# A change to a kernel

A Trainium2 kernel in raw Bass. Each change is traced through the code before it is run; then its result is given, and at the end why.

## The inputs

From the reference program:

~~~python
D_MODEL = 1024
BATCH = 1
SEQ = 512
DEPTH = 1
D_CONV = D_MODEL
CONV_K = 3
HEAD_DIM = 64
N_HEADS = D_MODEL // HEAD_DIM
N_KV_HEADS = 4
GROUP = N_HEADS // N_KV_HEADS
D_ATTN = N_HEADS * HEAD_DIM
D_KV = N_KV_HEADS * HEAD_DIM
WINDOW = 128
BLOCK = 128
ROPE_THETA = 10000.0
D_FF = 2816
N_MOD = 9
EPS = 1e-6
ADA_INIT = 0.5
NEG_INF = -1e30
IN_SPLITS = [D_CONV, D_CONV, D_CONV, D_ATTN, D_KV, D_KV, D_MODEL, D_MODEL]
IN_OFFSETS = [int(o) for o in np.cumsum(IN_SPLITS)[:-1]]
D_IN = int(sum(IN_SPLITS))
MEM_LEN = 256
MIX_WIDTH = D_MODEL
HGRN_WIDTH = MIX_WIDTH // 2
MLSTM_WIDTH = MIX_WIDTH - HGRN_WIDTH
HGRN_HEADS = 4
HGRN_HEAD_DIM = HGRN_WIDTH // HGRN_HEADS
MLSTM_HEADS = 4
MLSTM_HEAD_DIM = MLSTM_WIDTH // MLSTM_HEADS
CONV_WIDTH = 5
XATTN_HEADS = 4
XATTN_HEAD_DIM = D_MODEL // XATTN_HEADS
D_FF_2 = 4 * D_MODEL
CHUNK = 64
NORM_EPS = 1e-6
MLSTM_FGATE_BIAS = 3.0
D_IN_2 = 5 * HGRN_WIDTH + 4 * MLSTM_WIDTH + 4 * MLSTM_HEADS
_drawn_inputs = setup_inputs
def setup_inputs(seed=0):
    out = dict(first_inputs(seed))
    for name, value in second_inputs(seed + 1).items():
        if name != "x":
            out[name + "_2"] = value
    return out
def setup_inputs(seed=0):
    import zlib
    import numpy as np
    out = dict(_drawn_inputs(seed))
    spreads = {}
    factors = {'g_ffn1': 5.853,
     'sinks': 8.0,
     'g_ffn2': 6.203,
     'norm_xattn_2': 8.0,
     'norm_mem_2': 7.83,
     'hgrn_norm_2': 2.776,
     'mlstm_conv_b_2': 8.0,
     'mlstm_norm_2': 3.161,
     'norm_mlp_2': 6.451}
    for name, (base, spread) in spreads.items():
        noise = np.random.default_rng([zlib.crc32(name.encode()), seed]).standard_normal(out[name].shape)
        drawn = base * np.exp(spread * noise) if base else spread * noise
        out[name] = __import__('jax').numpy.asarray(drawn.astype(out[name].dtype))
    for name, factor in factors.items():
        out[name] = (out[name] * factor).astype(out[name].dtype)
    return out
~~~

## The kernel

This version passes the check below. Parts that the changes do not touch are left out, as marked.

~~~python
import math
from contextlib import ExitStack
import numpy as np
import concourse.bass as bass
from concourse import mybir
ALU = mybir.AluOpType
ACT = mybir.ActivationFunctionType
AX_X = mybir.AxisListType.X
F32 = mybir.dt.float32
F32R = mybir.dt.float32r
U8 = mybir.dt.uint8
P = 128
S = 512
D = 1024
DC = D // P
NB = S // P
# ... lines 17 to 30 left out
MLP_PARTS = 4
SCORE_SCALE = HD ** -0.5
XATTN_SCALE = (D // NH2) ** -0.5
# ... lines 34 to 45 left out
V_GATE = V_FFN[1] + V_FFN_LEN
# ... lines 47 to 51 left out
V_MLP = V_XO + DC
V_END = V_MLP + 2 * MLP_PARTS * DC
# ... lines 54 to 78 left out
N_MEM, N_FFN1, N_MIX, N_FFN2, N_FINAL, N_XATTN, N_MLP, N_OUT, N_MIX2 = range(9)
GAIN = {N_FFN1: 0, N_MIX: 1, N_FFN2: 2, N_FINAL: 3, N_MIX2: 4, N_MEM: 5, N_XATTN: 6, N_MLP: 7, N_OUT: 8}
# ... lines 81 to 89 left out
CON, N_CON = columns(("ident", P), ("ones", P), ("rot", P), ("tri", 2 * P), ("win", 2 * P), ("sel", 8 * P))
SUM, NEG_MAX, SINK, DEN, RDEN, ROW_MAX = range(6)
def build(nc, x_in, mem_in, vec_in, con_in, rope_in, mask_in, w8_in, w6_in, out):
    with ExitStack() as ctx:
        def sb(name, shape, dt=F32):
            return ctx.enter_context(nc.sbuf_tensor(name, shape, dt))
        def sem(name):
            return ctx.enter_context(nc.semaphore(name))
        bank = [ctx.enter_context(nc.psum_tensor(f"bank{i}", [P, S], F32)) for i in range(8)]
        raw = [sb(f"raw{i}", [P, DC * P]) for i in range(4)]
        whi = [sb(f"whi{i}", [P, DC * P], F32R) for i in range(2)]
        wlo = [sb(f"wlo{i}", [P, DC * P], F32R) for i in range(2)]
        xT = sb("xT", [P, DC, S])
        hhi = sb("hhi", [P, DC, S], F32R)
        hlo = sb("hlo", [P, DC, S], F32R)
        ghi = sb("ghi", [P, DC, S], F32R)
        glo = sb("glo", [P, DC, S], F32R)
        mem_hi = ghi[:, 0:4, :].rearrange("p c (a t) -> p (c a) t", t=MEM)
        mem_lo = glo[:, 0:4, :].rearrange("p c (a t) -> p (c a) t", t=MEM)
# ... lines 109 to 115 left out
        eps_col = sb("eps_col", [P, 1])
# ... lines 117 to 124 left out
        square = [sb(f"square{i}", [P, S]) for i in range(2)]
        square_sum = sb("square_sum", [P, S])
        rstd = sb("rstd", [P, S])
# ... lines 128 to 172 left out
        ml_h = (gate_in[1][:], square_sum[:])
# ... lines 174 to 181 left out
        xv = place(2, D)
# ... lines 183 to 190 left out
        ones = con[:, CON["ones"]:CON["ones"] + P]
# ... lines 192 to 201 left out
        small_in, con_landed, mask_landed = sem("small_in"), sem("con_landed"), sem("mask_landed")
        rope_in_s = sem("rope_landed")
        x_landed = sem("x_landed")
        mem_landed = sem("mem_landed")
        xvT_done, xv_done, kv_out, kv_in = sem("xvT_done"), sem("xv_done"), sem("kv_out"), sem("kv_in")
        landed = [sem(f"landed{i}") for i in range(4)]
        w_hi = sem("w_hi")
        w_split = sem("w_split")
        unit_done = sem("unit_done")
        evac = [sem(f"evac{i}") for i in range(2)]
        ada_step = sem("ada_step")
        ada_done = sem("ada_done")
        cact_ready = sem("cact_ready")
        setup_v = sem("setup_v")
        setup_a = sem("setup_a")
        mods_done = sem("mods_done")
        sq_done, sq_added, sum_done = sem("sq_done"), sem("sq_added"), sem("sum_done")
        rstd_ln, rstd_done = sem("rstd_ln"), sem("rstd_done")
        normed_done, h_hi, h_ready = sem("normed_done"), sem("h_hi"), sem("h_ready")
        op_src, op_hi, op_ready = sem("op_src"), sem("op_hi"), sem("op_ready")
        rot_done, rope_mul, rope_done = sem("rot_done"), sem("rope_mul"), sem("rope_done")
        vT_done, vtok_done = sem("vT_done"), sem("vtok_done")
        conv_step, pad_done = sem("conv_step"), sem("pad_done")
        score_done, masked, row_max, neg_max = sem("score_done"), sem("masked"), sem("row_max"), sem("neg_max")
        sink_sum, exp_done, den_done, rden_done = sem("sink_sum"), sem("exp_done"), sem("den_done"), sem("rden_done")
        prob_done, turned, turned_out = sem("prob_done"), sem("turned"), sem("turned_out")
        pv_done, pv_out, x_half = sem("pv_done"), sem("pv_out"), sem("x_half")
        gated = sem("gated")
        gate_chain, acol_done = sem("gate_chain"), sem("acol_done")
        sig_done, fk_done = sem("sig_done"), sem("fk_done")
        lev_done, lev_taken, decay, sc_taken = sem("lev_done"), sem("lev_taken"), sem("decay"), sem("sc_taken")
        o2_done, hsq_done, hsum_done, hln_done, hrs_done, hnorm_t = (
            sem("o2_done"), sem("hsq_done"), sem("hsum_done"), sem("hln_done"), sem("hrs_done"), sem("hnorm_t"))
        tap_done, qk_done = sem("tap_done"), sem("qk_done")
        rows_exp, rows_out, neg_m_in, em_in = sem("rows_exp"), sem("rows_out"), sem("neg_m_in"), sem("em_in")
        pair_done, dm_done, s_exp, s_done = sem("pair_done"), sem("dm_done"), sem("s_exp"), sem("s_done")
        nd_done, abs_done, ml_step = sem("nd_done"), sem("abs_done"), sem("ml_step")
# ... lines 239 to 245 stand in the diff
                return eng.wait_ge(x_landed, 16)
            if n == N_MEM:
                return eng.wait_ge(mem_landed, 16)
            v = {N_MIX: V_MIX - DC, N_FFN2: V_WO, N_FINAL: V_GATE - DC, N_XATTN: V_WO2, N_MLP: V_XO,
                 N_OUT: V_END - DC}[n] + c
            eng.wait_ge(evac[v % 2], v // 2 + 1)
        def norm_src(n, c):
            return memT[:, c, :] if n == N_MEM else xT[:, c, :]
        def width(n):
            return MEM if n == N_MEM else S
        NORMED_AT = {N_MEM: 0, N_FFN1: 0, N_MIX: 8, N_FFN2: 16, N_FINAL: 24, N_XATTN: 32, N_MLP: 32, N_OUT: 32}
        def gain_col(n, c):
            return gscale[:, GAIN[n] * DC + c:GAIN[n] * DC + c + 1]
        H_AT = {N_MEM: 0, N_FFN1: 8, N_MIX: 16, N_FFN2: 24, N_MIX2: 32, N_XATTN: 40, N_MLP: 48}
# ... lines 260 to 293 left out
        def _(sp):
# ... lines 295 to 298 left out
            user = {raw_of(v): (w_split, v + 1) for v in range(V_END)}
# ... lines 300 to 311 left out
            for part, kc in enumerate(FF_PARTS):
# ... lines 313 to 317 left out
                with sp.Fori(1, kc // 2) as i:
                    for k in range(4):
                        sp.wait_ge(w_split, v0 + k - 1 + 4 * i)
# ... lines 321 to 328 left out
            def run(v0, v1, w0, kc=DC):
                for k in range(4):
                    load_at(raw_of(v0 + k), w0 + k, kc)
                if v1 - v0 >= 8:
                    with sp.Fori(1, (v1 - v0) // 4) as i:
                        for k in range(4):
                            sp.wait_ge(w_split, v0 + k - 3 + 4 * i)
# ... lines 336 to 342 left out
            run(V_XQ, V_END, kv0 + 2 * DC)
            sp.wait_ge(stored, 16 * DC)
        @block.gpsimd
        def _(pool):
# ... lines 347 to 349 left out
            pool.dma_start(xT[:], x_in).then_inc(x_landed, 16)
# ... lines 351 to 371 left out
            for n in range(N_OUT + 1):
# ... lines 373 to 387 left out
                for c in range(1, DC - 1):
                    pool.wait_ge(sq_done, DC * n + c + 1)
                    if c > 1:
                        pool.wait_ge(sq_added, (DC - 2) * n + c - 1)
                    nc.gpsimd.tensor_tensor(square_sum[:, 0:w], square_sum[:, 0:w], square[c % 2][:, 0:w],
                                            ALU.add).then_inc(sq_added, 1)
                    if n == N_FINAL:
# ... lines 395 to 397 left out
                        nc.gpsimd.tensor_tensor(fsq_sum, fsq_sum, fsq[c % 2], ALU.add).then_inc(fsq_added, 1)
        @block.scalar
        def _(act):
            nxt = [0]
            def split(v, dv=0, u=None, du=0):
# ... lines 403 to 405 left out
                if v >= 2 or not isinstance(dv, int):
                    act.wait_ge(unit_done, v - 1 + 4 * dv)
                nc.scalar.activation(whi[v % 2][:, 0:kc * P], raw[u % 4][:, 0:kc * P], ACT.Copy).then_inc(w_hi, 1)
            def split_next(v):
                if nxt[0] <= v + 1 < V_END:
                    split(v + 1)
                    nxt[0] = v + 2
            def norm_square(n, c):
# ... lines 414 to 417 left out
                if c > 2:
                    act.wait_ge(sq_added, (DC - 2) * n + c - 2)
                dst = square_sum if c == 0 else square[c % 2]
                nc.scalar.activation(dst[:, 0:w], norm_src(n, c), ACT.Square).then_inc(sq_done, 1)
            def norm_stats(n, start=0, second=None):
                w = width(n)
                if second is not None:
                    split(second)
                    nxt[0] = second + 1
                for c in range(start, DC):
                    norm_square(n, c)
                stats(n)
            def stats(n):
                root, src = (mem_rstd, bank[4][:, 0:MEM]) if n == N_MEM else (rstd[:], bank[4][:])
                act.wait_ge(sum_done, n + 1)
                if NORMED_AT[n] > 0:
                    act.wait_ge(normed_done, NORMED_AT[n])
                nc.scalar.activation(root, src, ACT.Ln, bias=eps_col[:, 0:1], scale=1.0 / D).then_inc(rstd_ln, 1)
                act.wait_ge(rstd_ln, n + 1)
                nc.scalar.activation(root, root, ACT.Exp, scale=-0.5).then_inc(rstd_done, 1)
            def scaled_hi(n, c):
                x_ready(act, n, c)
                scale = fin_mix[:, 0, c:c + 1] if n == N_FINAL else gain_col(n, c)
                nc.scalar.activation(h_out(n, c)[0], norm_src(n, c), ACT.Identity, bias=zero_col[:, 0:1],
                                     scale=scale).then_inc(h_hi, 1)
            def shifted_hi(n, c):
                act.wait_ge(normed_done, NORMED_AT[n] + c + 1)
                nc.scalar.activation(hhi[:, c, :], normed[c % 2][:], ACT.Identity, bias=shift(n, c)).then_inc(h_hi, 1)
# ... lines 446 to 448 left out
            def operand_hi(j, c):
                nc.scalar.activation(ghi[:, c, :], opnd[j % 2][:], ACT.Copy).then_inc(op_hi, 1)
            def evacuate(v, out_ap, func, bias=None, scale=1.0, n=S):
                b = bank[v % 2][:, 0:n]
                if bias is None:
                    nc.scalar.activation(out_ap, b, func, scale=scale).then_inc(evac[v % 2], 1)
                else:
                    nc.scalar.activation(out_ap, b, func, bias=bias, scale=scale).then_inc(evac[v % 2], 1)
            def swiglu(f):
                base, j0 = V_FFN[f], J_FFN[f]
                for part, kc in enumerate(FF_PARTS):
                    v0, j1 = base + 24 * part, j0 + 8 * part
                    def body(i, last):
                        ru = 2 if f == 0 else 1
                        for k in range(2):
# ... lines 464 to 472 left out
                            elif not last:
# ... lines 474 to 477 left out
                            if isinstance(i, int):
                                g = slice(2 * i + k, 2 * i + k + 1)
# ... lines 480 to 482 left out
                            nc.scalar.activation(ghi[:, g, :], opnd[k][:].unsqueeze(1), ACT.Copy).then_inc(op_hi, 1)
                    body(0, False)
                    with act.Fori(1, kc // 2 - 1) as i:
# ... lines 486 to 497 left out
            nc.scalar.activation(lbt[:, 1, :], lbt[:, 0, :], ACT.Exp).then_inc(setup_a, 1)
# ... lines 499 to 540 left out
            def step_exp(i, S_, n_keys_lo, sink):
                act.wait_ge(neg_max, i + 1)
                for hh in range(4):
                    ins = nc.scalar.activation(S_[i % 2][:, hh, n_keys_lo:], S_[i % 2][:, hh, n_keys_lo:], ACT.Exp,
                                               bias=stat[:, i % 2, NEG_MAX, hh:hh + 1],
# ... lines 546 to 594 left out
            for c in range(DC):
# ... lines 596 to 598 left out
                nc.scalar.activation(ghi[:, c, :], qT[:, c, :], ACT.Copy).then_inc(op_hi, 1)
# ... lines 600 to 609 left out
            norm_stats(N_FFN2, DC - 1, V_FFN[1] + 1)
# ... lines 611 to 616 left out
            nc.scalar.activation(rstd[:], bank[4][:], ACT.Ln, bias=eps2_col[:, 0:1], scale=1.0 / D).then_inc(fr_ln, 1)
            act.wait_ge(sum_done, N_FINAL + 1)
            nc.scalar.activation(square_sum[:], bank[5][:], ACT.Ln, bias=eps_col[:, 0:1],
                                 scale=1.0 / D).then_inc(rstd_ln, 1)
            act.wait_ge(fr_ln, 1)
            nc.scalar.activation(rstd[:], rstd[:], ACT.Exp, scale=-0.5).then_inc(fr_done, 1)
            act.wait_ge(rstd_ln, N_FINAL + 1)
            nc.scalar.activation(square_sum[:], square_sum[:], ACT.Exp, scale=-0.5).then_inc(rstd_done, 1)
# ... lines 625 to 628 left out
            nc.scalar.activation(row["z"][0:8, :], row["z"][0:8, :], ACT.Identity,
                                 bias=vcol("b_gate", 1, 8)).then_inc(gate_chain, 1)
            nc.scalar.activation(row["ig"][0:8, :], row["ig"][0:8, :], ACT.Identity,
                                 bias=vcol("b_gate", 0, 8)).then_inc(gate_chain, 1)
# ... lines 633 to 635 left out
            nc.scalar.activation(row["t"][0:8, :], row["t"][0:8, :], ACT.Exp, scale=-1.0).then_inc(gate_chain, 1)
            act.wait_ge(gate_chain, 4)
            nc.scalar.activation(row["t"][0:8, :], row["t"][0:8, :], ACT.Ln, bias=1.0).then_inc(gate_chain, 1)
# ... lines 639 to 649 left out
            def group_unit(v):
                if v < V_ML:
# ... lines 652 to 655 left out
                    if k in (1, 2):
                        f, kk, bnd = s[f"f{k - 1}"], s[f"k{k - 1}"], 4 * (k - 1) + h
                        nc.scalar.activation(kk, f, ACT.Sigmoid, bias=neg_b_in[:, col:col + 1],
                                             scale=-1.0).then_inc(sig_done, 1)
                        nc.scalar.activation(f, f, ACT.Sigmoid, bias=b_in(col)).then_inc(sig_done, 1)
                        act.wait_ge(sig_done, 4 * h + 2 * k - 1)
                        nc.scalar.activation(kk, kk, ACT.Identity, bias=zero_col[:, 0:1],
                                             scale=lbs[:, 1, bnd:bnd + 1]).then_inc(fk_done, 1)
                        act.wait_ge(sig_done, 4 * h + 2 * k)
                        nc.scalar.activation(f, f, ACT.Identity, bias=lbs[:, 0, bnd:bnd + 1],
                                             scale=lbs[:, 1, bnd:bnd + 1]).then_inc(unit_in, 1)
                    else:
                        dst, func = unit_dst(v), ACT.Identity if k == 3 else ACT.Silu
                        nc.scalar.activation(dst, dst, func, bias=b_in(col)).then_inc(unit_in, 1)
                else:
# ... lines 671 to 674 left out
                    nc.scalar.activation(dst, dst, func, bias=b_in(col)).then_inc(unit_in, 1)
# ... lines 676 to 678 left out
            def silu_qk(h, k):
                act.wait_ge(tap_done, 10 * h + 5 * k + 5)
                nc.scalar.activation(ml_qk[h % 2][k], ml_qk[h % 2][k], ACT.Silu,
                                     bias=vcol("mconv_b", 4 * k + h)).then_inc(qk_done, 1)
# ... lines 683 to 688 left out
            def decays(h):
# ... lines 690 to 692 left out
                for b in range(NB):
                    for dr in range(2):
                        t0, t1, at_ = s_range(dr, b)
                        bias = acol[:, dr, b, 4 * dr + h:4 * dr + h + 1]
                        d = at_ + b * P - t0
                        ins = nc.scalar.activation(sT[h % 2][:, d:d + P], ml_dm[:, dr, b * P:(b + 1) * P], ACT.Exp, bias=bias)
                        lo, hi = ((b + 1) * P, S) if dr == 0 else (0, b * P)
                        if lo < hi:
                            ins = nc.scalar.activation(sT[h % 2][:, at_ + lo - t0:at_ + hi - t0], neg_m[:, dr, lo:hi], ACT.Exp,
                                                       bias=bias)
                    ins.then_inc(s_exp, 1)
            def head_square(src):
                nc.scalar.activation(square[0][:], src, ACT.Square).then_inc(hsq_done, 1)
            def head_rstd(h):
                act.wait_ge(hsum_done, h + 1)
                nc.scalar.activation(square[1][:], bank[4][:], ACT.Ln, bias=eps_col[:, 0:1],
                                     scale=1.0 / P).then_inc(hln_done, 1)
                act.wait_ge(hln_done, h + 1)
                nc.scalar.activation(square[1][:], square[1][:], ACT.Exp, scale=-0.5).then_inc(hrs_done, 1)
            def head_hi(h):
                act.wait_ge(op_src, h + 1)
                nc.scalar.activation(ghi[:, h, :], opnd[h % 2][:], ACT.Copy).then_inc(op_hi, 1)
# ... lines 715 to 724 left out
            for h, units in unit_groups():
                for sl, v in enumerate(units):
# ... lines 727 to 734 left out
                    if sl == 1 and h == 0:
                        act.wait_ge(gate_chain, 14)
                        for r0 in (64, 96):
                            nc.scalar.activation(gate_rows[r0:r0 + 8, :], gate_rows[r0:r0 + 8, :], ACT.Exp).then_inc(rows_exp, 1)
# ... lines 739 to 805 left out
            for c in range(DC + 4):
# ... lines 807 to 815 left out
                if c >= 5 and c % 2 == 1:
                    act.wait_ge(pv_out, 16 + (c - 5) // 2 + 1)
                    for e in range(2):
                        nc.scalar.activation(ghi[:, c - 5 + e, :], xq[:, c - 5 + e, :], ACT.Copy).then_inc(op_hi, 1)
# ... lines 820 to 826 left out
            def mlp(i, last):
                for c in range(DC):
                    v = V_MLP + c
                    split(v + 1, 4 * i, raw_of(v + 1), 4 * i)
                    if c == 0 and isinstance(i, int) and i == 0:
                        stats(N_MLP)
                    act.wait_ge(evac[v % 2], v // 2 + 1 + 8 * i)
                    act.wait_ge(op_ready, J_MLP + c - 1 + DC * i)
                    nc.scalar.activation(opnd[c % 2][:], gate_in[c % 2][:], ACT.Square).then_inc(op_src, 1)
                    act.wait_ge(op_src, 8 + c + 1 + DC * i)
                    nc.scalar.activation(ghi[:, c, :], opnd[c % 2][:], ACT.Copy).then_inc(op_hi, 1)
                for c in range(DC):
                    v = V_MLP + DC + c
                    if c < DC - 1 or not last:
                        split(v + 1, 4 * i, raw_of(v + 1), 4 * i)
                    if last and c > 0:
                        norm_square(N_OUT, c - 1)
            mlp(0, False)
# ... lines 845 to 854 stand in the diff
            def split(v, dv=0):
                kc = chunks_of(v)
                u = raw_of(v)
                dve.wait_ge(w_hi, v + 1 + 4 * dv)
                nc.vector.tensor_tensor(wlo[v % 2][:, 0:kc * P], raw[u % 4][:, 0:kc * P],
                                        whi[v % 2][:, 0:kc * P].bitcast(F32), ALU.subtract).then_inc(w_split, 1)
            def split_next(v):
                if nxt[0] <= v + 1 < V_END:
                    split(v + 1)
                    nxt[0] = v + 2
            def stt(out_ap, in0, scalar, in1, op0, op1):
                return nc.vector.scalar_tensor_tensor(out=out_ap, in0=in0, scalar=scalar, in1=in1, op0=op0, op1=op1)
            def norm(n):
                dve.wait_ge(rstd_done, n + 1)
                for c in range(DC):
                    if n in H_AT:
                        if c >= 2:
                            shifted_lo(n, c - 2)
                        norm_scale(n, c)
                    else:
                        stt(xT[:, c, :], xT[:, c, :], gain_col(n, c), rstd[:], ALU.mult, ALU.mult).then_inc(normed_done, 1)
                if n in H_AT:
                    shifted_lo(n, DC - 2)
                    shifted_lo(n, DC - 1)
            def norm_scale(n, c):
                dve.wait_ge(h_ready, H_AT[n] + max(c - 1, 0))
                stt(normed[c % 2][:], xT[:, c, :], gain_col(n, c), rstd[:], ALU.mult, ALU.mult).then_inc(normed_done, 1)
            def shifted_lo(n, c):
                dve.wait_ge(h_hi, H_AT[n] + c + 1)
                stt(hlo[:, c, :], normed[c % 2][:], shift(n, c), hhi[:, c, :].bitcast(F32), ALU.add,
                    ALU.subtract).then_inc(h_ready, 1)
            def scaled_lo(n, c):
                scale = fin_mix[:, 0, c:c + 1] if n == N_FINAL else gain_col(n, c)
                dve.wait_ge(h_hi, H_AT[N_MIX2 if n == N_FINAL else n] + c + 1)
                hi, lo = h_out(n, c)
                stt(lo, norm_src(n, c), scale, hi.bitcast(F32), ALU.mult, ALU.subtract).then_inc(h_ready, 1)
            def operand_lo(j, c, src=None, bufs=None):
                hi, lo = bufs or (ghi, glo)
# ... lines 893 to 895 left out
            def residual(v, c, scale=None, dv=0):
                dve.wait_ge(unit_done, v + 1 + 4 * dv)
                if scale is None:
                    ins = nc.vector.tensor_tensor(xT[:, c, :], bank[v % 2][:], xT[:, c, :], ALU.add)
                else:
                    ins = stt(xT[:, c, :], bank[v % 2][:], scale, xT[:, c, :], ALU.mult, ALU.add)
                ins.then_inc(evac[v % 2], 1)
            def ada(a, da=0):
# ... lines 904 to 908 left out
                for c in range(DC):
# ... lines 910 to 912 left out
                    else:
                        dve.wait_ge(ada_step, DC * (a - ADA_HEAD_N) + c + DC * da)
                        ins = stt(acc, w, cact[:, c:c + 1], acc, ALU.mult, ALU.add)
                    ins.then_inc(ada_step, 1)
            def take_mods(a0, a1, upto=None):
                dve.wait_ge(ada_done, upto or a1)
                nc.vector.tensor_tensor(mods[:, a0:a1], bank[7][:, a0:a1], vec[:, VEC["b_ada"] + a0:VEC["b_ada"] + a1],
                                        ALU.add).then_inc(mods_done, 1)
            def swiglu(f):
                base, j0 = V_FFN[f], J_FFN[f]
                for part, kc in enumerate(FF_PARTS):
                    v0, j1 = base + 24 * part, j0 + 8 * part
                    def body(i, last):
                        for k in range(2):
# ... lines 927 to 933 left out
                            elif not last:
# ... lines 935 to 945 left out
                            if isinstance(i, int):
                                g = slice(2 * i + k, 2 * i + k + 1)
                            else:
                                g = bass.ds(2 * i + k, 1)
                            nc.vector.tensor_tensor(glo[:, g, :], opnd[k][:].unsqueeze(1), ghi[:, g, :].bitcast(F32),
                                                    ALU.subtract).then_inc(op_ready, 1)
                    body(0, False)
                    with dve.Fori(1, kc // 2 - 1) as i:
# ... lines 954 to 962 left out
                    for c in range(DC):
# ... lines 964 to 966 left out
                        residual(v + c, c, mod(2 if f == 0 else 8, c))
                        if f == 1 and part == 2:
# ... lines 969 to 971 left out
                            stt(fsq_sum if c == 0 else fsq[c % 2], xT[:, c, :], fin_mix[:, 1, c:c + 1], xT[:, c, :],
# ... lines 973 to 978 left out
            for t, val in ((zero_col, 0.0), (eps_col, EPS), (eps2_col, EPS * EPS)):
# ... lines 980 to 993 left out
            nc.vector.tensor_scalar(lbs[:, 1, :], lbs[:, 0, :], -1.0, 1.0, ALU.mult, ALU.add).then_inc(setup_v, 1)
# ... lines 995 to 1000 left out
            nc.vector.tensor_scalar(fin_mix[:, 1, :], fin_mix[:, 1, :], EPS, None, ALU.add).then_inc(setup_v, 1)
# ... lines 1002 to 1015 left out
            stt(gscale[:, 0:DC], mods[:, DC:2 * DC], 1.0, gain[:, 0:DC], ALU.add, ALU.mult).then_inc(mods_done, 1)
# ... lines 1017 to 1030 left out
            for n in (N_MIX, N_FFN2):
                k = SH[n] + 1
                g = slice(GAIN[n] * DC, (GAIN[n] + 1) * DC)
                stt(gscale[:, g], mods[:, k * DC:(k + 1) * DC], 1.0, gain[:, g], ALU.add, ALU.mult).then_inc(mods_done, 1)
# ... lines 1035 to 1038 left out
            nc.vector.tensor_tensor(level_mask[:], mask_f32[:, 0::2, :], mask_f32[:, 1::2, :], ALU.add).then_inc(pad_done, 1)
            nc.vector.tensor_scalar(tri, tri, BIG, -BIG, ALU.mult, ALU.add)
            split_next(V_MIX)
            norm(N_MIX)
# ... lines 1043 to 1046 left out
            for j in range(10):
# ... lines 1048 to 1059 left out
                nc.vector.tensor_tensor(dst, ra, rb, ALU.add).then_inc(rope_done, 1)
# ... lines 1061 to 1065 left out
            def softmax_first(i, S_, lo, sink, scale):
# ... lines 1067 to 1072 left out
                for a in range(2):
                    src = bank[2 + a][:].rearrange("p (h k) -> p h k", k=2 * P)[:, :, lo:]
                    dst = S_[p][:, 2 * a:2 * a + 2, lo:]
                    if sink:
                        mask = win[:, lo:].unsqueeze(1).to_broadcast([P, 2, 2 * P - lo])
                        stt(dst, src, scale, mask, ALU.mult, ALU.add).then_inc(masked, 1)
                    else:
                        nc.vector.tensor_scalar(dst, src, scale, None, ALU.mult).then_inc(masked, 1)
# ... lines 1081 to 1083 left out
                if sink:
                    g = i // 4
                    stt(stat[:, p, NEG_MAX, :], stat[:, p, ROW_MAX, :], -1.0, neg_sink[:, 4 * g:4 * g + 4], ALU.mult,
                        ALU.min).then_inc(neg_max, 1)
                    dve.wait_ge(neg_max, i + 1)
                    nc.vector.tensor_tensor(stat[:, p, SINK, :], stat[:, p, NEG_MAX, :],
                                            vec[:, VEC["sinks"] + 4 * g:VEC["sinks"] + 4 * g + 4],
                                            ALU.add).then_inc(sink_sum, 1)
# ... lines 1092 to 1094 left out
            def softmax_last(i, S_, lo, sink):
# ... lines 1096 to 1098 left out
                if sink:
                    nc.vector.tensor_tensor(stat[:, p, DEN, :], den, stat[:, p, SINK, :], ALU.add).then_inc(den_done, 1)
# ... lines 1101 to 1138 left out
            def gate_unit(v, base):
                c, k = divmod(v - base, 2)
                split_next(v)
                if k == 1:
# ... lines 1143 to 1147 left out
                    else:
# ... lines 1149 to 1151 left out
                        nc.vector.tensor_tensor(merged[:, c, :], merged[:, c, :], conv_out, ALU.add).then_inc(gated, 1)
# ... lines 1153 to 1180 left out
            def unit_evac(v):
# ... lines 1182 to 1186 left out
                nc.vector.tensor_tensor(unit_dst(v), bank[v % 2][:], rstd[:], ALU.mult).then_inc(evac[v % 2], 1)
            def x_final(c):
                dve.wait_ge(rstd_done, N_FINAL + 1)
                stt(xT[:, c, :], xT[:, c, :], gain_col(N_FINAL, c), square_sum[:], ALU.mult,
                    ALU.mult).then_inc(normed_done, 1)
            scaled_lo(N_FINAL, DC - 1)
            split_next(V_GATE)
            for dr in range(2):
                for t in "qk":
                    for cols in (slice(0, 2), slice(S + 2, S + 4)):
                        ins = nc.vector.memset(ml[dr][t][:, cols], 0.0)
# ... lines 1198 to 1201 left out
            nc.vector.tensor_tensor(R["z"], bank[2][0:8, :], rstd[0:8, :], ALU.mult)
            nc.vector.tensor_tensor(R["ig"], bank[V_GATE % 2][0:8, :], rstd[0:8, :], ALU.mult).then_inc(evac[V_GATE % 2], 1)
# ... lines 1204 to 1212 left out
            link(stt(R["lf"], R["z"], 0.0, R["t"], ALU.min, ALU.subtract))
            for dr in range(2):
# ... lines 1215 to 1219 left out
                link(nc.vector.tensor_tensor_scan(rev(R[f"cum{dr}"]), rev(R["lf"]), rev(R["lf"]), 0.0, ALU.add, ALU.bypass))
# ... lines 1221 to 1223 left out
                link(stt(gate_rows[64 + 32 * dr:72 + 32 * dr, :], R["t"], -1.0, R[f"cum{dr}"], ALU.mult, ALU.subtract))
            def head_out(h, src, gname, gate):
                dve.wait_ge(hrs_done, h + 1)
                stt(normed[0][:], src, vcol(gname, h % NH2), square[1][:], ALU.mult, ALU.mult).then_inc(hnorm_t, 1)
# ... lines 1228 to 1236 left out
            def update(s, m):
                f0, f1 = fsrc(s, 0, m), fsrc(s, 1, m)
                n, blk = S >> (m + 1), 1 << m
                if m < LEVELS:
                    for dr, f in enumerate((f0, f1)):
# ... lines 1242 to 1272 left out
            nc.vector.tensor_scalar(acol[:].rearrange("p a b c -> p (a b c)"), bank[3][:, 0:64], MLSTM_LOG_SCALE, None,
                                    ALU.add).then_inc(acol_done, 1)
            def tap(h, k, j):
# ... lines 1276 to 1282 left out
                else:
                    dve.wait_ge(tap_done, 10 * h + 5 * k + j)
                    ins = stt(dst, src, w, dst, ALU.mult, ALU.add)
                ins.then_inc(tap_done, 1)
            def taps(h, first, last):
                for i in range(first, last):
                    tap(h, *divmod(i, 5))
            def masked_rows(h):
# ... lines 1291 to 1293 left out
                for dr in range(2):
                    nc.vector.tensor_tensor(ml_dm[:, dr, :].rearrange("p (b t) -> p b t", t=P),
                                            neg_m[:, dr, :].rearrange("p (b t) -> p b t", t=P),
                                            tri[:, dr, :].unsqueeze(1).to_broadcast([P, NB, P]), ALU.add).then_inc(dm_done, 1)
# ... lines 1298 to 1305 left out
            def steps(h):
# ... lines 1307 to 1316 left out
                nc.vector.tensor_tensor(ml_h[0], ml_h[0], ml_h[1], ALU.add).then_inc(ml_step, 1)
# ... lines 1318 to 1320 left out
            for h, units in unit_groups():
                s = hg[h % 2]
                for sl, v in enumerate(units):
                    if sl == 0:
                        dve.wait_ge(fk_done, 2 * h + 2)
                        dve.wait_ge(unit_in, 5 * h + 3)
                        nc.vector.tensor_tensor(normed[1][:], s["k0"], s["k1"], ALU.add).then_inc(decay, 1)
# ... lines 1328 to 1400 left out
            for c in range(DC):
# ... lines 1402 to 1404 left out
                residual(V_WO2 + c, c)
# ... lines 1406 to 1410 left out
            for c in range(DC + 4):
                if c < DC:
# ... lines 1413 to 1416 left out
                    nc.vector.tensor_tensor(xq[:, c, :], bank[v % 2][:], rstd[:], ALU.mult).then_inc(evac[v % 2], 1)
# ... lines 1418 to 1426 left out
            for c in range(DC):
# ... lines 1428 to 1430 left out
                residual(V_XO + c, c)
            scaled_lo(N_MLP, DC - 1)
            def mlp(i, last):
                for c in range(DC):
                    v = V_MLP + c
                    split(v + 1, 4 * i)
                    dve.wait_ge(unit_done, v + 1 + 16 * i)
                    dve.wait_ge(op_src, 8 + c - 1 + DC * i)
                    if c == 0 and isinstance(i, int) and i == 0:
                        dve.wait_ge(rstd_done, N_MLP + 1)
                    stt(gate_in[c % 2][:], bank[v % 2][:], 0.0, rstd[:], ALU.max, ALU.mult).then_inc(evac[v % 2], 1)
                    dve.wait_ge(op_hi, J_MLP + c + 1 + DC * i)
                    nc.vector.tensor_tensor(glo[:, c, :], opnd[c % 2][:], ghi[:, c, :].bitcast(F32),
                                            ALU.subtract).then_inc(op_ready, 1)
                for c in range(DC):
# ... lines 1446 to 1457 stand in the diff
                kc = chunks_of(v)
                hi, lo = src
                pe.wait_ge(w_split, v + 1 + 4 * dv)
                if v >= 2 or not isinstance(dv, int):
                    pe.wait_ge(evac[v % 2], v // 2 + 2 * dv)
                wh, wl = whi[v % 2], wlo[v % 2]
                dst = bank[v % 2][:, 0:n]
                for c in range(kc):
                    if first is not None:
                        pe.wait_ge(first[0], first[1] + c + 1)
                    ws = slice(c * P, (c + 1) * P)
                    nc.tensor.matmul(dst, wh[:, ws], hi[:, c, :], start=c == 0, stop=False)
                    nc.tensor.matmul(dst, wh[:, ws], lo[:, c, :], start=False, stop=False)
                    ins = nc.tensor.matmul(dst, wl[:, ws], hi[:, c, :], start=False, stop=c == kc - 1)
                ins.then_inc(unit_done, 1)
            def unit_pair(v, src, first):
                hi, lo = src
                pe.wait_ge(w_split, v + 2)
# ... lines 1476 to 1478 left out
                for k in range(DC + 2):
                    for u, c in ((v, k), (v + 1, k - 2)):
# ... lines 1481 to 1484 left out
                        ws = slice(c * P, (c + 1) * P)
                        wh, wl, dst = whi[u % 2], wlo[u % 2], bank[u % 2]
                        nc.tensor.matmul(dst[:], wh[:, ws], hi[:, c, :], start=c == 0, stop=False)
                        nc.tensor.matmul(dst[:], wh[:, ws], lo[:, c, :], start=False, stop=False)
                        ins = nc.tensor.matmul(dst[:], wl[:, ws], hi[:, c, :], start=False, stop=c == DC - 1)
                        if c == DC - 1:
                            ins.then_inc(unit_done, 1)
            def unit_part(v, src, c0, c1, first=None):
                hi, lo = src
                if c0 == 0:
                    pe.wait_ge(w_split, v + 1)
                    pe.wait_ge(evac[v % 2], v // 2)
                wh, wl, dst = whi[v % 2], wlo[v % 2], bank[v % 2]
                for c in range(c0, c1):
                    if first is not None:
                        pe.wait_ge(first[0], first[1] + c + 1)
                    ws = slice(c * P, (c + 1) * P)
                    nc.tensor.matmul(dst[:], wh[:, ws], hi[:, c, :], start=c == 0, stop=False)
                    nc.tensor.matmul(dst[:], wh[:, ws], lo[:, c, :], start=False, stop=False)
                    ins = nc.tensor.matmul(dst[:], wl[:, ws], hi[:, c, :], start=False, stop=c == DC - 1)
                if c1 == DC:
                    ins.then_inc(unit_done, 1)
            def running(n):
                for _ in range(n):
                    nc.tensor.matmul(bank[5][:, 0:P], ones, rot, start=True, stop=True)
            H, G, M = (hhi, hlo), (ghi, glo), (mem_hi, mem_lo)
            def ada(a, da=0):
                pe.wait_ge(ada_step, DC * (a - ADA_HEAD_N + 1) + DC * da)
                col = slice(a + da, a + da + 1) if isinstance(da, int) else bass.ds(a + da, 1)
                nc.tensor.matmul(bank[7][:, col], ada_acc[a % 4], ones[:, 0:1], start=True,
                                 stop=True).then_inc(ada_done, 1)
            def norm_sum(n):
                b = bank[5 if n == N_FINAL else 4][:, 0:width(n)]
                pe.wait_ge(sq_added, (DC - 2) * (n + 1))
                nc.tensor.matmul(b, ones, square_sum[:, 0:width(n)], start=True, stop=False)
                pe.wait_ge(sq_done, DC * (n + 1))
                nc.tensor.matmul(b, ones, square[1][:, 0:width(n)], start=False, stop=True).then_inc(sum_done, 1)
            def swiglu(f):
                base, j0 = V_FFN[f], J_FFN[f]
                n = (N_FFN1, N_FFN2)[f]
                for part, kc in enumerate(FF_PARTS):
# ... lines 1526 to 1539 left out
                    with pe.Fori(1, kc // 2) as i:
# ... lines 1541 to 1564 left out
            for c in range(DC):
                ada_head(2 * c)
                ada_head(2 * c + 1)
                if c == 1:
                    pe.wait_ge(con_landed, 16)
                    norm_sum(N_MEM)
                if c == 6:
                    norm_sum(N_FFN1)
# ... lines 1573 to 1578 left out
            norm_sum(N_MIX)
# ... lines 1580 to 1637 left out
            for i in range(16):
                scores(i)
                for a, v in enumerate(slot_units(i)):
# ... lines 1641 to 1654 left out
            norm_sum(N_FFN2)
            running(20)
            swiglu(1)
            def gate_rows_of(dst, off):
                wh, wl = whi[V_GATE % 2], wlo[V_GATE % 2]
                for c in range(DC):
                    pe.wait_ge(h_ready, H_AT[N_MIX2] + c + 1)
                    ws = slice(c * P + off, c * P + off + 8)
                    nc.tensor.matmul(dst[0:8, :], wh[:, ws], hhi[:, c, :], start=c == 0, stop=False)
                    nc.tensor.matmul(dst[0:8, :], wh[:, ws], hlo[:, c, :], start=False, stop=False)
                    ins = nc.tensor.matmul(dst[0:8, :], wl[:, ws], hhi[:, c, :], start=False, stop=c == DC - 1)
                return ins
            pe.wait_ge(w_split, V_GATE + 1)
# ... lines 1668 to 1670 left out
            nc.tensor.matmul(bank[4][:], ones, fsq_sum, start=True, stop=False)
            pe.wait_ge(fsq_done, DC)
            nc.tensor.matmul(bank[4][:], ones, fsq[1], start=False, stop=True).then_inc(fsum_done, 1)
            norm_sum(N_FINAL)
# ... lines 1675 to 1696 left out
            def hg_item(h, z):
# ... lines 1698 to 1733 left out
                for k, (lhs, rhs) in enumerate(todo):
# ... lines 1735 to 1747 left out
            def head_sum(h):
# ... lines 1749 to 1751 left out
                nc.tensor.matmul(bank[4][:], ones, square[0][:], start=True, stop=True).then_inc(hsum_done, 1)
            for h, units in unit_groups():
                for sl, v in enumerate(units):
# ... lines 1755 to 1772 left out
            def num_den(h, b):
# ... lines 1774 to 1781 left out
                last = b == NB - 1
                for dr in range(2):
                    t0, t1, at_ = s_range(dr, b)
                    for lhs, dst in ((v, bank[6 + dr]), (ones, bank[(5, 3)[dr]])):
# ... lines 1786 to 1788 left out
                        ins = nc.tensor.matmul(dst[:, t0 + own:t1], lhs, sT[h % 2][:, at_ + own:at_ + t1 - t0], start=b == 0,
                                               stop=last)
                    if last:
# ... lines 1792 to 1861 left out
            norm_sum(N_XATTN)
            unit_part(V_XQ, H, 5, DC, first=(h_ready, H_AT[N_XATTN]))
            for c in range(DC + 4):
# ... lines 1865 to 1876 left out
                            ins = nc.tensor.matmul(bank[2 + n // 2][:, (n % 2) * 2 * P:(n % 2 + 1) * 2 * P],
                                                   xq[:, 2 * hh + e, n * P:(n + 1) * P], xk[:, 2 * hh + e, :],
                                                   start=e == 0, stop=e == 1)
                    ins.then_inc(score_done, 1)
                if c >= 3 and c % 2 == 1 and c < DC + 3:
                    turn_probs(16 + (c - 3) // 2, x_prob, range(2))
                if c >= 4 and c % 2 == 0:
                    hh = c // 2 - 2
                    pe.wait_ge(turned_out, 16 + hh + 1)
                    pe.wait_ge(pv_out, 16 + hh)
                    for e in range(2):
                        for kb in range(2):
                            ins = nc.tensor.matmul(bank[6 + e][:], xv[:, kb, (2 * hh + e) * P:(2 * hh + e + 1) * P],
                                                   x_probT[:, kb, :], start=kb == 0, stop=kb == 1)
# ... lines 1891 to 1900 stand in the diff
            unit_part(V_MLP, H, 5, DC, first=(h_ready, H_AT[N_MLP]))
            for c in range(1, DC):
# ... lines 1903 to 1911 stand in the diff
    con[i, CON["ident"] + i] = 1
    con[:, CON["ones"]:CON["ones"] + P] = 1
    for half in (0, HD):
        k = half + np.arange(HD // 2)
        con[k + HD // 2, CON["rot"] + k] = -1
        con[k, CON["rot"] + k + HD // 2] = 1
    con[:, CON["tri"]:CON["tri"] + P] = i[:, None] <= i[None, :]
    con[:, CON["tri"] + P:CON["tri"] + 2 * P] = i[:, None] >= i[None, :]
    diff = P + i[:, None] - np.arange(2 * P)[None, :]
    con[:, CON["win"]:CON["win"] + 2 * P] = np.where((diff >= 0) & (diff < P), 0, -1e30)
    for base in (0, 32, 64, 96):
        for r in range(8):
            con[base + r, CON["sel"] + r * P:CON["sel"] + (r + 1) * P] = 1
    mask = np.zeros((P, 2 * LEVELS, P), np.float32)
# ... lines 1926 to 1942 left out
def pack(a):
# ... lines 1944 to 1954 left out
    for part, (gu, down) in enumerate(swiglu(a["w1_gu"][0], a["w1_down"][0])):
# ... lines 1956 to 1964 left out
    b, c, u, q, k, v, zc, za = np.split(w_in, np.cumsum([D, D, D, D, 256, 256, D]), axis=1)
# ... lines 1966 to 1968 left out
    for gu, down in swiglu(a["w2_gu"][0], a["w2_down"][0]):
        w8.append(gu)
        (w8 if down.shape[2] == D else w6).append(down)
    w_in = a["w_in_2"][0]
    gates = np.zeros((D, P), np.float32)
    gates[:, :16] = w_in[:, 36 * P:]
    t = tiles(w_in[:, :36 * P]).reshape(9, 4, P, D)
    w8 += [tiles(gates), t[:5].transpose(1, 0, 2, 3).reshape(-1, P, D), t[5:].transpose(1, 0, 2, 3).reshape(-1, P, D),
           tiles(a["w_out_2"][0]), tiles(a["w_xkv_2"][0]), tiles(a["w_xq_2"][0]), tiles(a["w_xo_2"][0])]
    up = tiles(a["w_up_2"][0])
    for part in range(MLP_PARTS):
        w8 += [up[part * DC:(part + 1) * DC], tiles(a["w_down_2"][0][part * D:(part + 1) * D])]
    return np.concatenate(w8), np.concatenate(w6)
def pack_vectors(a):
    def cols(x):
# ... lines 1984 to 1988 left out
    for name, x in (("c", cols(a["c"])), ("b_ada", cols(a["b_ada"])), ("gain", cols(np.concatenate(gains))),
                    ("conv_w", cols(a["conv_w"])), ("b_in", cols(b_in[:36 * P])),
                    ("b_gate", b_in[36 * P:].reshape(2, 8).T), ("lb", cols(a["hgrn_lb_logits_2"])),
                    ("hgrn_g", cols(a["hgrn_norm_2"])), ("mconv_w", cols(a["mlstm_conv_w_2"])),
                    ("mconv_b", cols(a["mlstm_conv_b_2"])), ("mlstm_g", cols(a["mlstm_norm_2"])),
# ... lines 1994 to 1996 left out
def kernel(**inputs):
# ... lines 1998 to 2009 left out
    return np.ascontiguousarray(y.transpose(2, 1, 0)).reshape(1, S, D)
~~~

## The check

Each version is built for the chip and then run in the instruction-level simulator with its race detector on. The run must end, and the outputs must be finite and agree with the reference within bounds. A version can fail by a data race, a semaphore race, a deadlock, NaN or inf, wrong values, a read of memory that it has not written, or a refusal by the build. The simulator fills memory that was never written with NaN and refuses most reads of bytes that still belong to an earlier tile. The race detector takes semaphore waits and drains, with what follows from them, as order. Queue order serves between TensorE's matmuls and transposes, except in the row-tile case below; on another engine it does not order a compute instruction's write after an earlier compute instruction's read, whatever the distance. It also counts as data races, when nothing orders them, two engines on one PSUM bank and 32-partition quadrant, reads included; two matmuls from different row tiles of one tiling mode into one bank and quadrant; and two Pool instructions in which different Q7 cores both read or both write the same 16 partitions, the cores being counted from each operand's start partition. A wait on an engine's compute instruction covers its earlier compute instructions. Most reads of SBUF or PSUM bytes last written under another tensor's name are refused, padding included.

## Change 1, to the kernel above

~~~diff
--- before.py
+++ after.py
@@ -239,7 +239,11 @@
         fsq_done, fsq_added, fsum_done, fr_ln, fr_done = (
             sem("fsq_done"), sem("fsq_added"), sem("fsum_done"), sem("fr_ln"), sem("fr_done"))
         unit_in = sem("unit_in")
+        half_done, half_in, half_sq, half_sum, half_ln, half_root = (
+            sem("half_done"), sem("half_in"), sem("half_sq"), sem("half_sum"), sem("half_ln"), sem("half_root"))
         out_v, stored = sem("out_v"), sem("stored")
+        HALF = (slice(0, S // 2), slice(S // 2, S))
+        half_bank = (bank[(V_END - 1) % 2], bank[V_END % 2])
         block = ctx.enter_context(nc.Block())
         def x_ready(eng, n, c):
             if n == N_FFN1:
@@ -845,10 +849,19 @@
             with act.Fori(1, MLP_PARTS - 1) as i:
                 mlp(i, False)
             mlp(MLP_PARTS - 1, True)
-            norm_stats(N_OUT, DC - 1)
-            for c in range(DC):
-                act.wait_ge(normed_done, NORMED_AT[N_OUT] + c + 1)
-                act.dma_start(out[:, c, :], xT[:, c, :]).then_inc(stored, 16)
+            act.wait_ge(sq_added, (DC - 2) * N_OUT + DC - 3)
+            for hf, cols in enumerate(HALF):
+                act.wait_ge(half_in, hf + 1)
+                nc.scalar.activation(square[1][:, cols], xT[:, DC - 1, cols], ACT.Square).then_inc(half_sq, 1)
+                act.wait_ge(half_sum, hf + 1)
+                nc.scalar.activation(rstd[:, cols], bank[4 + hf][:, cols], ACT.Ln, bias=eps_col[:, 0:1],
+                                     scale=1.0 / D).then_inc(half_ln, 1)
+                act.wait_ge(half_ln, hf + 1)
+                nc.scalar.activation(rstd[:, cols], rstd[:, cols], ACT.Exp, scale=-0.5).then_inc(half_root, 1)
+            for hf, cols in enumerate(HALF):
+                for c in range(0, DC, 2):
+                    act.wait_ge(normed_done, NORMED_AT[N_OUT] + DC * hf + c + 2)
+                    act.dma_start(out[:, c:c + 2, cols], xT[:, c:c + 2, cols]).then_inc(stored, 16)
         @block.vector
         def _(dve):
             nxt = [0]
@@ -1446,12 +1459,22 @@
                     v = V_MLP + DC + c
                     if c < DC - 1 or not last:
                         split(v + 1, 4 * i)
-                    residual(v, c, dv=4 * i)
+                        residual(v, c, dv=4 * i)
             mlp(0, False)
             with dve.Fori(1, MLP_PARTS - 1) as i:
                 mlp(i, False)
             mlp(MLP_PARTS - 1, True)
-            norm(N_OUT)
+            for hf, cols in enumerate(HALF):
+                x = xT[:, DC - 1, cols]
+                dve.wait_ge(half_done, hf + 1)
+                nc.vector.tensor_tensor(x, half_bank[hf][:, cols], x, ALU.add).then_inc(half_in, 1)
+            for hf, cols in enumerate(HALF):
+                dve.wait_ge(half_root, hf + 1)
+                if hf == 0:
+                    dve.wait_ge(half_in, 2)
+                for c in range(DC):
+                    stt(xT[:, c, cols], xT[:, c, cols], gain_col(N_OUT, c), rstd[:, cols], ALU.mult,
+                        ALU.mult).then_inc(normed_done, 1)
         @block.tensor
         def _(pe):
             def unit(v, src, dv=0, n=S, first=None):
@@ -1891,10 +1914,10 @@
                     ins.then_inc(pv_done, 1)
             for c in range(DC):
                 unit(V_XO + c, G, first=(op_ready, J_XO) if c == 0 else None)
-            def mlp(i):
+            def mlp(i, last=False):
                 for c in range(DC):
                     unit(V_MLP + c, H, 4 * i)
-                for c in range(DC):
+                for c in range(DC - 1 if last else DC):
                     unit(V_MLP + DC + c, G, 4 * i, first=(op_ready, J_MLP + DC * i) if c == 0 else None)
             unit_part(V_MLP, H, 0, 5, first=(h_ready, H_AT[N_MLP]))
             norm_sum(N_MLP)
@@ -1903,9 +1926,33 @@
                 unit(V_MLP + c, H)
             for c in range(DC):
                 unit(V_MLP + DC + c, G, first=(op_ready, J_MLP) if c == 0 else None)
-            with pe.Fori(1, MLP_PARTS) as i:
+            with pe.Fori(1, MLP_PARTS - 1) as i:
                 mlp(i)
-            norm_sum(N_OUT)
+            mlp(MLP_PARTS - 1, True)
+            def half_part(hf, c0, c1):
+                v = V_END - 1
+                wh, wl, dst = whi[v % 2], wlo[v % 2], half_bank[hf][:, HALF[hf]]
+                for c in range(c0, c1):
+                    ws = slice(c * P, (c + 1) * P)
+                    nc.tensor.matmul(dst, wh[:, ws], ghi[:, c, HALF[hf]], start=c == 0, stop=False)
+                    nc.tensor.matmul(dst, wh[:, ws], glo[:, c, HALF[hf]], start=False, stop=False)
+                    ins = nc.tensor.matmul(dst, wl[:, ws], ghi[:, c, HALF[hf]], start=False, stop=c == DC - 1)
+                if c1 == DC:
+                    ins.then_inc(half_done, 1)
+            def half_sums(hf):
+                dst = bank[4 + hf][:, HALF[hf]]
+                pe.wait_ge(sq_added, (DC - 2) * (N_OUT + 1))
+                nc.tensor.matmul(dst, ones, square_sum[:, HALF[hf]], start=True, stop=False)
+                pe.wait_ge(half_sq, hf + 1)
+                nc.tensor.matmul(dst, ones, square[1][:, HALF[hf]], start=False, stop=True).then_inc(half_sum, 1)
+            pe.wait_ge(w_split, V_END)
+            for b in range(2):
+                pe.wait_ge(evac[b], (V_END - 1 - b) // 2)
+            half_part(0, 0, DC)
+            half_part(1, 0, DC // 2)
+            half_sums(0)
+            half_part(1, DC // 2, DC)
+            half_sums(1)
 def constants():
     con = np.zeros((P, N_CON), np.float32)
     i = np.arange(P)
~~~

### Trace

1. Inventory, in diff order.
   - Setup: six semaphores `half_*`, two column slices `HALF` (0:256 and 256:512), and `half_bank` = (bank of unit V_END-1, the other unit bank).
   - Scalar: `norm_stats(N_OUT, DC - 1)` and 8 stores become a half-wise Square, Ln and Exp on `square[1]` and `rstd` from banks 4 and 5, then 8 stores of two chunks by one half.
   - Vector: the last `residual` (c = 7 of the last part) is dropped. Two half adds from `half_bank` replace it, and half-wise final norms replace `norm(N_OUT)`.
   - Tensor: the Fori stops at part 2 and part 3 is unrolled without its last unit. Then come `half_part` and `half_sums`.

2. Semaphore arithmetic for the unit banks. `unit` waits `evac[v % 2]` for `v // 2`, and each unit's evacuation adds one, so after unit v is evacuated the count is `v // 2 + 1`. `x_ready` uses exactly that, `v // 2 + 1`, for unit V_END - DC + c. The number of units per part is 16, which is 8 per bank; `2 * dv` with dv = 4i gives 8i, in agreement.

3. Tensor part 3: `mlp(MLP_PARTS - 1, True)` has i = 3 and dv = 12. The w_split wait is v+1+48 and the evac wait v//2+24. The last down unit issued is c = 6, that is V_END-2, with w_split V_END-1. Weights alternate by parity, and 48 is even, so `whi[v % 2]` is right. Unit V_END-1 then uses `whi[(V_END-1) % 2]`, after `pe.wait_ge(w_split, V_END)`. Vector does that split at c = 6, since `c < DC - 1` holds, and its scalar half comes at c = 6 too. The weights are therefore present.

4. Are both banks free when `half_part` writes them? The guard is
   `for b in range(2): pe.wait_ge(evac[b], (V_END - 1 - b) // 2)`.
   `half_part(0)` writes bank (V_END-1)%2, whose last earlier unit is V_END-3. `half_part(1)` writes bank V_END%2, whose last earlier unit is V_END-2.
   - V_END even, say 6. Units 0 to 4 precede unit 5. Bank 1 held units 1 and 3 and needs 2; the guard gives (6-1-1)//2 = 2, enough. Bank 0 held 0, 2 and 4 and needs 3; the guard gives (6-1-0)//2 = 2, one short.
   - V_END odd, say 5. Bank 0 held 0 and 2 and needs 2; the guard gives 4//2 = 2, enough. Bank 1 held 1 and 3 and needs 2; the guard gives (5-1-1)//2 = 1, one short.
   Whichever the parity of V_END, the bank of `half_bank[1]` is waited one evacuation too early: the missing one is `residual(V_END-2, 6)`.

5. Does anything else order that residual before `half_part(1, 0, DC // 2)`? The residual is the vector instruction
   `tensor_tensor(xT[:, c, :], bank[v % 2][:], xT[:, c, :], ALU.add)`, or the stt form, which reads all 512 columns of the bank.
   - w_split V_END: in vector's c = 6 trip, `split(v + 1, 4 * i)` comes first and `residual(v, c, dv=4 * i)` after it. The increment to V_END precedes the residual, so the wait does not cover it.
   - The `op_ready` waits at c = 0 belong to vector's up loop, earlier still.
   - The residual itself waits unit_done of V_END-1 (count), which `ins.then_inc(unit_done, 1)` of unit V_END-2 raises. That orders the residual after the unit, not before the next writer.
   - `half_part(0, 0, DC)` has no waits. `half_part(1, 0, DC // 2)` has none either.
   - `half_sums(0)` waits sq_added 6*(N_OUT+1). Through scalar's `norm_square(N_OUT, 6)`, whose `x_ready` takes evac of V_END-2, this would cover the residual, but it is issued after the first four chunks of `half_part(1)` have been written.
   So the matmul with `start=c == 0` into columns 256:512 of that bank has no order against vector's read of the same columns.

6. Could time hide it? In practice the 24 matmuls of `half_part(0)` stand between, and the residual probably ends first. The check takes only semaphore waits, drains and what follows from them as order; matmul queue order relates tensor instructions to each other, not to vector. The PSUM page of the Trainium skill also treats a TensorE write against a VectorE read on one bank and quadrant as a collision, so the pair must be guarded by a semaphore. The finding stands as a data race.

7. Remaining places. Scalar `square[1]`: the chunk-5 square was in `square[1]`, read by Pool at its fifth add; the wait is (DC-2)*N_OUT + 5, which covers it. The halves of chunk 7 are then written into disjoint columns, and tensor reads each after `half_sq`.

8. Banks 4 and 5: bank 4 was last read by `stats(N_MLP)`, long before, through rstd_done and vector's evacuations. `half_sums(1)` goes to bank 5 while scalar reads bank 4, so the engines stay apart. Some of bank 5's older readers lie in left-out lines of earlier phases.

9. `rstd` rewrite by Ln: the last reader was vector's up-projection stt, before `half_in` 1, which scalar waits for. Vector's norm reads after `half_root`. In-place Ln and Exp are separated by `half_ln`.

10. xT: vector adds halves of chunk 7 and raises `half_in`. Its own later reads wait `half_in` 2. For chunks 0 to 6, scalar's squares precede `half_root`, and vector's residual increments of evac reached scalar through `x_ready`, then back. The hf = 0 norm of chunk 7 writes columns 0:256 while scalar squares 256:512, which are disjoint.

11. Stores: 8 DMAs add 16 each, 128 = `16 * DC`, as `sp.wait_ge(stored, 16 * DC)` asks. The wait NORMED_AT + 8*hf + c + 2 is 34 for hf 0 and c 0, meaning chunks 0 and 1 done, and 48 for the last. Both agree with 32 + 16 increments. No cycle appears: `half_sums(0)` needs half_sq 1, which needs half_in 1, which needs half_done 1, all issued before.

12. Weighing. The values and shapes look right and no hang is visible. One fault was found and it does not depend on the schedule: the bank of unit V_END-2 is rewritten by `half_part(1)` with a guard one short, and nothing else orders vector's residual read. The forecast is a data race on that PSUM bank.

Verdict before the run: it fails with a data race (chance of passing: 5 in 100).

### Result

The version failed with a data race.

~~~text
PsumBankConflict: PSUM bank conflict (core 0): PE WRITE(bank1) and the earlier DVE READ(bank1) both use PSUM bank 1, partitions 0-31, and nothing orders them: the earlier instruction is DVE instruction #1922 and engine PE is only synchronized with DVE instructions through #1921.
Prior Instruction I-7679 : DVE TensorTensor wait:S[unit_done]>=352 out=[dt.float32@xT_set+3072:[[4096, 128], [1, 512]]] in=[dt.float32@bank1_set:[[512, 128], [1, 512]], dt.float32@xT_set+3072:[[4096, 128], [1, 512]]] op=AluOpType.add  update:S[evac1]++1
Current Instruction I-17219 :  PE Matmult out=[dt.float32@bank1_set+256:[[512, 128], [1, 256]]] in=[dt.float32r@ghi_set+256:[[4096, 128], [1, 256]], dt.float32r@whi0_set:[[1024, 128], [1, 128]]] start_tensor_calc=True stop_tensor_calc=False tile_size=(128, 128) tile_position=(0, 0) 
~~~

## Trying a fix

Steps 4 and 5 found it: the PE WRITE to bank1 is the first matmul of `half_part(1, 0, DC // 2)`, and DVE #1922, which increments evac1, is the residual of V_END-2. A repair can wait for `evac[V_END % 2]` at `V_END // 2` there.

~~~diff
--- before.py
+++ after.py
@@ -1947,7 +1947,7 @@
                 nc.tensor.matmul(dst, ones, square[1][:, HALF[hf]], start=False, stop=True).then_inc(half_sum, 1)
             pe.wait_ge(w_split, V_END)
-            for b in range(2):
-                pe.wait_ge(evac[b], (V_END - 1 - b) // 2)
+            pe.wait_ge(evac[(V_END - 1) % 2], (V_END - 1) // 2)
             half_part(0, 0, DC)
+            pe.wait_ge(evac[V_END % 2], V_END // 2)
             half_part(1, 0, DC // 2)
             half_sums(0)
~~~

The message's unit_done>=352 gives V_END = 353. The waits become evac[0] at 176 before the first half and evac[1] at 176 before the second; the latter is raised by the residual of unit 351. That residual needs only unit_done 352, raised earlier, so no cycle arises. The printed counts for squares, roots and stores agree. What remains is a second fault hidden in bank 5's older readers or in left-out lines, which looks unlikely. Chance of passing: 90 in 100.

The patched version passed the check.

The run confirms that the wait for `evac[V_END % 2]` at `V_END // 2`, 176 where the old guard had 175, closes the conflict (the other bank's wait keeps its value, 176), and that no later fault shows in the check; the patched version was not run on a chip. The patch cures the fault and adds no more order than the banks need, since the wait for the second bank stands after `half_part(0, 0, DC)`, whose matmuls may still overlap the residual. Nothing of the change is given up. The printed code shows no other place to mend.

## Why change 1 failed

The rule that decides the case is that two engines on one PSUM bank and quadrant need an order between them. It stands in the check's description and on the Trainium skill's PSUM page, where the chip neither stalls nor arbitrates. Before the change no unit followed V_END-2 in its bank, and `unit` waits `v // 2`, which counts all earlier evacuations of the bank. The hazard is real on a chip: the 24 matmuls of `half_part(0)` stand between, but they do not order vector's read before the write.

The trace in hindsight. Steps 4 and 5 decided it and hold: the guard is one evacuation short for the bank of V_END-2, and neither `w_split` nor an earlier wait covers the residual. Step 4 worked both parities; the message settles that V_END is odd. Step 6's timing remark was a guess that no run shows. Step 8 left some of bank 5's older readers to left-out lines. The patched version, which changes only these waits, passed, so steps 7 to 11 met no objection from the check.

To carry over. When a last unit is split so that a second PSUM bank is taken early, recompute each bank's evacuation count, for both parities where the unit number is not known. Check too whether the other wait relied on is raised before or after the read it should cover.
